# A change to a kernel

A Trainium2 kernel in Tile. Each change is traced through the code before it is run; then its result is given, and at the end why.

## The inputs

From the reference program:

~~~python
D_MODEL = 1024
BATCH = 1
SEQ = 1024
DEPTH = 1
D_RNN = D_MODEL
RNN_BLOCKS = 8
RNN_BLOCK_W = D_RNN // RNN_BLOCKS
CONV_RNN = 4
RG_LRU_C = 8.0
DIFF_HEADS = 4
DIFF_HEAD_DIM = 64
DIFF_QK = DIFF_HEADS * 2 * DIFF_HEAD_DIM
DIFF_WIDTH = DIFF_HEADS * 2 * DIFF_HEAD_DIM
FOX_HEADS = 8
FOX_HEAD_DIM = 64
FOX_WIDTH = FOX_HEADS * FOX_HEAD_DIM
N_BUCKETS = 32
MAX_EXACT = N_BUCKETS // 2
MAX_DISTANCE = 128
Q_BLOCK = 128
D_FF = ((8 * D_MODEL // 3 + 127) // 128) * 128
CONV_FFN = 3
N_BRANCH = 3
EPS = 1e-6
IN_WIDTHS = (D_RNN, D_RNN, DIFF_QK, DIFF_QK, DIFF_WIDTH, FOX_WIDTH, FOX_WIDTH, FOX_WIDTH, FOX_HEADS, N_BRANCH * D_MODEL)
N_IN = int(sum(IN_WIDTHS))
IN_SPLITS = tuple(int(v) for v in np.cumsum(IN_WIDTHS)[:-1])
MIX_WIDTH = 2 * D_MODEL
SSD_WIDTH = MIX_WIDTH // 2
SSD_HEAD_DIM = 64
SSD_HEADS = SSD_WIDTH // SSD_HEAD_DIM
SSD_GROUPS = 2
SSD_HEADS_PER_GROUP = SSD_HEADS // SSD_GROUPS
SSD_STATE = 128
SSD_CONV = 4
SSD_CHUNK = 128
HGRN_WIDTH = MIX_WIDTH // 4
def setup_inputs(seed=0):
    out = dict(first_inputs(seed))
    for name, value in second_inputs(seed + 1).items():
        if name != "x":
            out[name + "_2"] = value
    return out
def setup_inputs(seed=0):
    import zlib
    import numpy as np
    out = dict(_drawn_inputs(seed))
    spreads = {}
    factors = {'rg_b_r': 64.0,
     'rg_b_i': 55.795,
     'diff_lq1': 8.0,
     'diff_subln_g': 4.408,
     'gate_b': 8.0,
     'norm2_g': 4.648,
     'ffn_conv_b': 4.464,
     'ssd_d_2': 2.671}
    for name, (base, spread) in spreads.items():
        noise = np.random.default_rng([zlib.crc32(name.encode()), seed]).standard_normal(out[name].shape)
        drawn = base * np.exp(spread * noise) if base else spread * noise
        out[name] = __import__('jax').numpy.asarray(drawn.astype(out[name].dtype))
    for name, factor in factors.items():
        out[name] = (out[name] * factor).astype(out[name].dtype)
    return out
~~~

## The kernel

This version passes the check below. Parts that the changes do not touch are left out, as marked.

~~~python
import math
from contextlib import ExitStack, contextmanager
from itertools import chain, islice
import numpy as np
import concourse.bass as bass
import concourse.tile as tile
from concourse import mybir
F32 = mybir.dt.float32
F32R = mybir.dt.float32r
I32 = mybir.dt.int32
AF = mybir.ActivationFunctionType
ALU = mybir.AluOpType
AX = mybir.AxisListType
PSUM = bass.MemoryType.PSUM
DRAM = bass.MemoryType.DRAM
P = 128
T = 1024
NT = 8
D = 1024
# ... lines 20 to 31 left out
        return math.trunc(v / q) * q
    a = cut(math.pi / 2, 11)
    b = cut(math.pi / 2 - a, 11)
    return a, b, math.pi / 2 - a - b
def constants():
    i = np.arange(P)
    oh = np.zeros((32, T), np.float32)
    for n in range(T):
        oh[bucket(T - 1 - n), n] = 1.0
    mk = np.zeros((7, P, P), np.int32)
    for lv in range(7):
        b = 64 >> lv
        mk[lv] = (i[:, None] // (2 * b) == i[None, :] // (2 * b)) & (i[:, None] % (2 * b) < b) & (i[None, :] % (2 * b) >= b)
    eye = np.eye(P, dtype=np.float32)
    return {
        "ident": eye,
        "onehot": oh,
        "flip": np.ascontiguousarray(eye[::-1]),
        "cmask": np.where(i[:, None] >= i[None, :], 0.0, 1e30).astype(np.float32),
        "hmask": mk,
        "triu": np.where(i[:, None] <= i[None, :], 0.0, -3e38).astype(np.float32),
    }
class K:
    def __init__(s, tc, I, C, ctx):
        s.tc, s.nc, s.I, s.C, s.ctx = tc, tc.nc, I, C, ctx
        pool = lambda name, bufs, **k: ctx.enter_context(tc.tile_pool(name=name, bufs=bufs, **k))
        s.cst = pool("cst", 1)
        s.small = pool("small", 4)
# ... lines 60 to 84 stand in the diff
        for c in main:
            owed += c * ratio
            while owed > 0:
                got = next(fill, None)
                if got is None:
                    break
                owed -= got
        for _ in fill:
            pass
    def consts(s):
        nc = s.nc
        s.ident = s.cst.tile([P, P], F32, name="ident")
        s.mh = s.cst.tile([P, 1], F32, name="mh")
        nc.gpsimd.memset(s.mh, -0.5)
        s.one = s.cst.tile([P, 1], F32, name="one")
        nc.gpsimd.memset(s.one, 1.0)
    VEC = [
        ("rnn_conv_w", 32), ("rnn_conv_b", 8), ("rg_b_r", 8), ("rg_b_i", 8), ("rg_a", 8),
        ("gate_b", 24), ("diff_subln_g", 1),
        ("ffn_conv_w", 132), ("ffn_conv_b", 44),
        ("ssd_conv_w_2", 48), ("ssd_conv_b_2", 12), ("ssd_norm_w_2", 8), ("hgrn_norm_w_2", 4),
        ("s5_norm_w_2", 4), ("hgrn_lower_bounds_2", 4), ("s5_glu_b_2", 8), ("s5_d_2", 4),
    ]
    def vectors(s, vp):
        nc = s.nc
        rows = sum(r for _, r in s.VEC)
        nb = (rows + P - 1) // P
        s.cv = s.cst.tile([P, nb * P], F32, name="cv")
        s.col = {}
        raw = vp.tile([P, nb, P], F32, name="vraw")
        nc.gpsimd.memset(raw, 0.0)
        at = 0
# ... lines 117 to 128 left out
        for b in range(nb):
            t = s.tt()
# ... lines 131 to 135 left out
    def wload(s, src, shape):
        raw = s.wp.tile(shape, F32, name=s.nm("wr"), tag="wr", bufs=s.NW[0])
        s.nc.sync.dma_start(out=raw, in_=src)
        hi = s.wp.tile(shape, F32R, name=s.nm("wh"), tag="wh", bufs=s.NW[1])
        lo = s.wp.tile(shape, F32R, name=s.nm("wl"), tag="wl", bufs=s.NW[2])
        return s.split(raw, hi, lo, s.weng)
    NW = (3, 4, 4)
    def wc(s, src, c0, n=P):
        return s.wload(src[:, :, c0 : c0 + n], [P, src.shape[1], n])
# ... lines 145 to 159 left out
        ps = ps[:, half * 512 : half * 512 + 512]
# ... lines 161 to 165 left out
    def proj_c(s, ps, w, H, m=P):
# ... lines 167 to 178 left out
    def proj_cy(s, ps, w, H, m=P):
# ... lines 180 to 184 left out
                s.mm(ps[:m, f], a, h[:, k, :], k == 0, False)
                s.mm(ps[:m, f], a, l[:, k, :], False, False)
                s.mm(ps[:m, f], b, h[:, k, :], False, k == nk - 1)
            if k % 2:
                yield 2.6
    def proj_t(s, ps, w, H, t):
        h, l = (H[0], H[2]) if t < 4 else (H[1], H[3])
        c = (t % 4) * P
        for i, (k, whi, wlo) in enumerate(w):
            st, sp = i == 0, i == len(w) - 1
            a, b = h[:, k, c : c + P], l[:, k, c : c + P]
            s.mm(ps, a, whi, st, False)
            s.mm(ps, a, wlo, False, False)
            s.mm(ps, b, whi, False, sp)
    def slot(s, b=False, shape=(P, 8, 512)):
        return (s.hb if b else s.hp).tile(list(shape), F32R, name=s.nm("H"), tag="H")
    def newH(s):
        return [s.slot() for _ in range(4)]
    def rstd(s, ss, n, cols=1):
        nc = s.nc
        v = s.small.tile([P, cols], F32, name=s.nm("var"), tag=f"var{cols}")
        r = s.small.tile([P, cols], F32, name=s.nm("rstd"), tag=f"rstd{cols}")
        nc.gpsimd.tensor_scalar(out=v, in0=ss, scalar1=1.0 / n, scalar2=EPS, op0=ALU.mult, op1=ALU.add)
        for c in range(cols):
            nc.gpsimd.tensor_tensor(out=r[:, c : c + 1], in0=v[:, c : c + 1], in1=s.mh, op=ALU.pow)
        return r
    def to_H(s, xn, H, t, new=None):
# ... lines 212 to 218 stand in the diff
            for k in range(n):
                nc.tensor.transpose(ps[:, k * P : (k + 1) * P], xn[:, (k0 + k) * P : (k0 + k + 1) * P], s.ident)
            ps = ps.rearrange("p (k c) -> p k c", c=P)
            o = hi[:, k0 : k0 + n, c : c + P]
            nc.scalar.activation(o, ps, AF.Copy)
            nc.vector.tensor_tensor(out=lo[:, k0 : k0 + n, c : c + P], in0=ps, in1=o.bitcast(F32), op=ALU.subtract)
    def bcast(s, pool, src, n, name, bufs=1):
        t = pool.tile([P, n], F32, name=s.nm(name), tag=name, bufs=bufs)
        s.nc.sync.dma_start(out=t, in_=src.partition_broadcast(P))
        return t
    def norm(s, xt, G, pool, tag="xn", bufs=2):
        nc = s.nc
        xn = pool.tile([P, D], F32, name=s.nm("xn"), tag=tag, bufs=bufs)
        ss = s.sm("ssq")
        nc.scalar.activation(xn, xt, AF.Square, accum_out=ss)
        r = s.rstd(ss, D)
        nc.vector.scalar_tensor_tensor(out=xn, in0=xt, scalar=r, in1=G, op0=ALU.mult, op1=ALU.mult)
        return xn
    def stage_h1(s, p, bias):
        nc = s.nc
        w_in = s.I["w_in"][0].rearrange("(k p) c -> p k c", p=P)
        H = s.newH()
        G = None
        s.pre = []
        for t in range(NT):
            xt = p.tile([P, D], F32, name=s.nm("x"), tag="x", bufs=4)
            nc.sync.dma_start(out=xt, in_=s.I["x"][0, t * P : (t + 1) * P, :])
            if t == 0:
                nc.sync.dma_start(out=s.ident, in_=s.C["ident"])
                G = s.bcast(p, s.I["norm1_g"][0], D, "g1")
            if t == 4:
                s.pre = [(s.pp(), s.wc(w_in, j * P)) for j in range(2)]
            if t in (4, 5):
                s.proj_h(*s.pre[t - 4], H, 0)
            s.to_H(s.norm(xt, G, p, "xn", 4), H, t, s.tt if t > 4 and t % 2 else s.pp)
            if t in (1, 3):
                next(bias, None)
        for ps, w in s.pre:
            s.proj_h(ps, w, H, 1)
        return H
    def gates(s, p, H, out):
        nc = s.nc
        w_in = s.I["w_in"][0].rearrange("(k p) c -> p k c", p=P)
        gb = s.cst.tile([P, 24], F32, name="gbh")
        nc.vector.tensor_scalar(out=gb, in0=s.cv[:, s.col["gate_b"] : s.col["gate_b"] + 24], scalar1=0.5, scalar2=None, op0=ALU.mult)
        for j in range(24):
            w = s.wc(w_in, 5128 + j * P)
            ps = s.pp()
            yield from s.proj_cy(ps, w, H)
            g = p.tile([P, T], F32, name=s.nm("g"), tag="g", bufs=2)
            nc.scalar.activation(g, ps, AF.Tanh, bias=gb[:, j : j + 1], scale=0.5)
            nc.sync.dma_start(out=out[j], in_=g)
            yield 0.0
    def rnn(s, p, H, out, gates):
        nc = s.nc
        w_in = s.I["w_in"][0].rearrange("(k p) c -> p k c", p=P)
        v = lambda n: p.tile([P, 8], F32, name=n, bufs=1)
        av = s.cv[:, s.col["rg_a"] : s.col["rg_a"] + 8]
        sp = s.softplus(av, -1.0, lambda: p.tile([P, 8], F32, name=s.nm("sp"), tag=s.nm("sp")))
        nsp8, sp8 = v("nsp8"), v("sp8")
        nc.vector.tensor_scalar(out=sp8, in0=sp, scalar1=8.0, scalar2=None, op0=ALU.mult)
        nc.vector.tensor_scalar(out=nsp8, in0=sp, scalar1=-8.0, scalar2=None, op0=ALU.mult)
        gw = []
        for n in ("rg_w_r", "rg_w_i"):
            raw = p.tile([P, 8, P], F32, name=n + "raw", tag="a2", bufs=1)
            nc.sync.dma_start(out=raw, in_=s.I[n][0].rearrange("n c d -> c n d"))
            gw.append(s.split(raw, p.tile([P, 8, P], F32R, name=n + "h", bufs=1), p.tile([P, 8, P], F32R, name=n + "l", bufs=1)))
        big = lambda n, b, dt=F32: p.tile([P, T], dt, name=s.nm(n), tag=n, bufs=b)
        def conv(j):
            if j < 2:
                ps = s.pre[j][0]
            else:
                ps = s.pp()
                s.proj_c(ps, s.wc(w_in, j * P), H)
# ... lines 293 to 299 left out
        def ri(j, x):
            res = []
            for (wh, wl), bias in zip(gw, ("rg_b_r", "rg_b_i")):
                ps = s.pp()
# ... lines 304 to 325 left out
        def gate(j, r, h):
            ps = s.pp()
            s.proj_c(ps, s.wc(w_in, 1024 + j * P), H)
# ... lines 329 to 332 left out
        for g in range(5):
# ... lines 334 to 339 left out
            if g == 0:
                for _ in islice(gates, 5):
                    pass
# ... lines 343 to 371 left out
    def lam_and_bias(s, p, TBd):
# ... lines 373 to 379 left out
        for hf in range(2):
            t = s.tt()
# ... lines 382 to 388 left out
        for h in range(4):
# ... lines 390 to 393 left out
            for hf in range(2):
                t = s.tt()
# ... lines 396 to 411 left out
    def qk(s, p, w, H, scale, tag, res):
        nc = s.nc
        ps = s.pp()
# ... lines 415 to 418 left out
        for c, (r, o) in enumerate((halves, halves[::-1])):
            if l is not None:
                nc.scalar.activation(h[o, c, :], ps[r], AF.Copy, scale=scale)
            nc.scalar.activation(h[r, c, :], ps[r], AF.Copy, scale=scale)
            nc.vector.scalar_tensor_tensor(out=h[o, c, :] if l is None else l[r], in0=ps[r], scalar=scale, in1=h[r, c, :].bitcast(F32), op0=ALU.mult, op1=ALU.subtract)
        res.append((h, l))
    def att_proj(s, p, H, u, R):
        w_in = s.I["w_in"][0].rearrange("(k p) c -> p k c", p=P)
        base, i = (2048, u) if u < 4 else (3584, u - 4)
        res = []
        yield from s.qk(p, s.wc(w_in, base + i * P), H, -0.125, "q", res)
        yield from s.qk(p, s.wc(w_in, base + 512 + i * P), H, 1.0, "k", res)
        q, k = res
        if u % 2 == 0:
            s.V = [p.tile([P, NT, P], F32, name=s.nm("v"), tag="v", bufs=3) for _ in range(2)]
            w = s.wt(w_in, base + 1024 + i * P)
            for t in range(0, NT, 2):
                ps = s.pp()
# ... lines 437 to 452 left out
    def transpose_row(s, pt, w, nk):
        nc = s.nc
        for b0 in range(0, nk // P, 4):
            nb = min(4, nk // P - b0)
            t = s.tt()
            for b in range(nb):
                nc.tensor.transpose(t[:, b * P : b * P + P], w[:, (b0 + b) * P : (b0 + b + 1) * P], s.ident)
            t3 = t.rearrange("p (b c) -> p b c", c=P)
            if b0 == 0:
                nc.scalar.activation(pt[:, b0 : b0 + nb, :], t3[:, :nb, :], AF.Copy)
            else:
                nc.vector.tensor_copy(pt[:, b0 : b0 + nb, :], t3[:, :nb, :])
    def sm(s, n):
        return s.small.tile([P, 1], F32, name=s.nm(n), tag=n)
    def diff_steps(s, p, R, u, tb, nlam, g8, out):
        nc = s.nc
        q, k, v = R[u]
        def first(i, res):
            nk = (i + 1) * P
            E, S = [], []
            for c in range(2):
                ps = s.ss()
# ... lines 475 to 488 left out
        def second(i, e, r0, res):
# ... lines 490 to 492 left out
            o = s.tt()
            for b in range(i + 1):
                nc.tensor.matmul(out=o[:, :P], lhsT=pt[:, b, :], rhs=v[:, b, :], start=b == 0, stop=b == i)
            ob = p.tile([P, P], F32, name=s.nm("ob"), tag="ob", bufs=2)
            ssq = s.sm("ssqo")
            nc.scalar.activation(ob, o[:, :P], AF.Square, scale=r0, accum_out=ssq)
            rs = s.rstd(ssq, P)
            nc.vector.tensor_scalar(out=ob, in0=o[:, :P], scalar1=r0, scalar2=rs, op0=ALU.mult, op1=ALU.mult)
            res += [i, ob]
            yield 0.22 * (i + 1)
        def third(i, ob):
            t = s.tt()
            nc.tensor.transpose(t[:, :P], ob, s.ident)
# ... lines 506 to 525 left out
    def fox_forget(s, p, gp, H, out):
        nc = s.nc
        w_in = s.I["w_in"][0].rearrange("(k p) c -> p k c", p=P)
        ps = s.pp()
        s.proj_c(ps, s.wc(w_in, 5120, 8), H, 8)
# ... lines 531 to 536 left out
        rows = d.rearrange("h (c t) -> (h c) t", t=P)
        nc.sync.dma_start(out=d, in_=z)
        parts = wide()[:64].rearrange("p (n t) -> p n t", t=P)
        at = iter(range(NT))
        take = lambda: parts[:, next(at), :]
        x = take()
        nc.sync.dma_start(out=x, in_=rows)
# ... lines 544 to 550 left out
    def fox_steps(s, p, R, u, mask, csum, out):
# ... lines 552 to 554 left out
        for a in range(2):
            nb = p.tile([P, T], F32, name=s.nm("nb"), tag="nb", bufs=2)
            nc.sync.dma_start(out=nb, in_=csum[(u - 4) * 2 + a].partition_broadcast(P))
            nc.vector.tensor_scalar(out=nb, in0=nb, scalar1=-1.0, scalar2=None, op0=ALU.mult)
            NB.append(nb)
        def first(i, out):
            nk = (i + 1) * P
            res = []
            for a in range(2):
                ps = s.ss()
# ... lines 565 to 577 left out
            out += [i, res]
        def second(i, res, out):
            ob = p.tile([P, P], F32, name=s.nm("ob"), tag="ob", bufs=2)
            pts = []
            for e, _ in res:
                pt = p.tile([P, NT, P], F32, name=s.nm("pt"), tag="pt", bufs=2)
                s.transpose_row(pt, e, (i + 1) * P)
                pts.append(pt)
                yield 0.11 * (i + 1)
            o = s.tt()
            for a, (pt, (_, r0)) in enumerate(zip(pts, res)):
                oa = o[:, a * 64 : a * 64 + 64]
                for b in range(i + 1):
                    nc.tensor.matmul(out=oa, lhsT=pt[:, b, :], rhs=v[:, b, a * 64 : a * 64 + 64], start=b == 0, stop=b == i)
                nc.vector.tensor_scalar(out=ob[:, a * 64 : a * 64 + 64], in0=oa, scalar1=r0, scalar2=None, op0=ALU.mult)
                yield 0.22 * (i + 1)
            out += [i, ob]
        def third(i, ob):
            t = s.tt()
            nc.tensor.transpose(t[:, :P], ob, s.ident)
            yT = p.tile([P, P], F32, name=s.nm("yT"), tag="yT", bufs=2)
            nc.scalar.activation(yT, t[:, :P], AF.Copy)
            nc.sync.dma_start(out=out[:, i * P : i * P + P], in_=yT)
        yield from s.stages(first, second, third)
    def stage_branches(s, YR, YD, YF, G, MR, TBd):
        nc = s.nc
        GATES = (4, 3, 4, 2, 4, 3, 3, 0)
        with ExitStack() as x:
# ... lines 606 to 612 stand in the diff
                    s.vectors(vp)
                    for _ in bias:
                        pass
                gates = s.gates(gp, H, G)
# ... lines 617 to 623 stand in the diff
                g8 = c1.tile([P, 1], F32, name="g8")
                nc.vector.tensor_scalar(out=g8, in0=s.vec("diff_subln_g"), scalar1=1.0 - (0.8 - 0.6 * math.exp(0.0)), scalar2=None, op0=ALU.mult)
                p = x.enter_context(s.tc.tile_pool(name="att", bufs=1))
                s.pend = [None, None]
                R = {}
                for _ in s.att_proj(p, H, 0, R):
                    pass
                for u in range(8):
                    if u < 4:
                        tb = p.tile([P, T], F32, name=s.nm("tb"), tag="nb", bufs=2)
                        nc.sync.dma_start(out=tb, in_=TBd[u])
                        main = s.diff_steps(p, R, u, tb, s.nlam, g8, YD[u])
                    else:
                        main = s.fox_steps(p, R, u, mask, csum, YF[u - 4])
                    if u == 7:
                        main = chain(main, s.behind(), s.behind())
                    def fill():
                        if u == 1:
                            yield s.fox_forget(p, gp, H, csum)
                        if u < 7:
                            yield from s.att_proj(p, H, u + 1, R)
                        yield from islice(gates, 5 * GATES[u])
                        if u == 7:
                            yield from s.merge_rnn(gp, G, YR, YD, MR)
                    n = 10.4 * (GATES[u] + (2 if u < 7 else 8) + (2 if u in (1, 3, 5) else 0) + (1 if u == 1 else 0))
                    s.weave(main, fill(), n / (24.0 if u < 4 else 36.0))
    def merge_rnn(s, p, G, YR, YD, MR):
# ... lines 651 to 659 left out
        for d in range(NT):
            w = s.wc(src, d * P)
            g = big()
            nc.sync.dma_start(out=g, in_=G[d])
            ps = s.pp()
# ... lines 665 to 668 left out
    def load_Y(s, p, Y, bufs):
        y4 = [s.slot(False, (P, 2, 4, 512)) for _ in range(2)]
# ... lines 671 to 677 left out
    def merge(s, p, m, G, MR, Yt, YF, M):
        nc = s.nc
        nk = 4
        for b, wn in enumerate(("w_br_diff", "w_br_fox"), 1):
# ... lines 682 to 686 left out
            for d in range(NT):
                w = s.wc(src, d * P)
                g = p.tile([P, T], F32, name=s.nm("gl"), tag="g", bufs=3)
                nc.sync.dma_start(out=g, in_=G[b * 8 + d])
                if b == 1:
                    nc.sync.dma_start(out=m[:, d, :], in_=MR[d])
                ps = s.pp()
# ... lines 694 to 702 left out
    def wout(s, p, M, x2, H):
# ... lines 704 to 708 left out
        for c in range(2):
            w = s.wt(src, c * 256)
            for t in range(0, NT, 4):
                ps = s.pp().rearrange("p (t c) -> p t c", c=256)
# ... lines 713 to 718 left out
        xn = None
        late = []
        for t in range(NT):
            if t < NT:
                ps = s.pp()
# ... lines 724 to 726 left out
            if t:
                if t % 4 == 1:
                    H[t // 4], H[2 + t // 4] = (s.slot() for _ in range(2))
                if t < NT - 1:
                    s.to_H(xn, H, t - 1)
            if t < NT - 2:
                xn = s.norm(x2[:, t, :], G2, p, "g", 3)
            else:
                late.append(s.norm(x2[:, t, :], G2, s.wp, "wr", s.NW[0]))
            yield 6.1
        s.defer(H, late)
    def defer(s, H, late):
        def rest(new):
            for t, xn in enumerate(late, NT - len(late)):
                s.to_H(xn, H, t, new)
        s.rest = rest
    def stage_ffn(s, H, x2, x3, H3out=True):
# ... lines 744 to 747 left out
        with ExitStack() as x:
            p = x.enter_context(s.tc.tile_pool(name="ff", bufs=2))
# ... lines 750 to 752 left out
            def ups(g):
                act = s.slot(True, (P, 2, 2, T))
                for j in range(2):
                    f = 2 * g + j
                    U = []
                    ws = [(off, s.pp(), s.wc(up, (off + f) * P)) for off in (0, NF)] if f == 0 else []
                    for half in range(2):
                        for _, ps, w in ws:
                            s.proj_h(ps, w, H, half)
                        if ws and not half:
                            s.rest(s.ss)
                    for q, off in enumerate((0, NF)):
                        if ws:
                            ps = ws[q][1]
                        else:
                            ps = s.pp()
                            s.proj_c(ps, s.wc(up, (off + f) * P), H)
# ... lines 770 to 780 left out
            def downs(gs, acts):
# ... lines 782 to 785 left out
                rows, late = [], []
                for t in range(NT):
                    ps = s.ss()
# ... lines 789 to 799 left out
                    if last:
                        if t % 4 == 2:
                            H3[t // 4], H3[2 + t // 4] = (s.slot() for _ in range(2))
                        if t > 1:
                            s.to_H(rows[t - 2], H3, t - 2)
                        xf = s.norm(x2[:, t, :], Gf, p, "u", 4)
                        nc.sync.dma_start(out=x3[t], in_=xf)
                        if t < NT - 2:
                            rows.append(s.norm(xf, Gp, p, "u", 4))
                        else:
                            late.append(s.norm(xf, Gp, s.wp, "wr", s.NW[0]))
# ... lines 811 to 832 left out
    def ts(s, out, a, s1, op0, s2=None, op1=None):
        if op1 is None:
# ... lines 835 to 921 left out
    def s5_prep(s, p):
        nc = s.nc
        I = s.I
        new = lambda n, sh, tag=None: p.tile([P] + sh, F32, name="p_" + n, tag="p_" + (tag or n))
# ... lines 926 to 928 left out
        lr, li = new("lr", [16]), new("li", [16])
        for i, o in enumerate((lr, li)):
            t = s.pp()
# ... lines 932 to 934 left out
        step = new("step", [16])
# ... lines 936 to 938 left out
        br, bi = new("br", [16, 16], "W0"), new("bi", [16, 16], "W1")
        for o, n in ((br, "s5_b_re_2"), (bi, "s5_b_im_2")):
            nc.sync.dma_start(out=o, in_=I[n][0].rearrange("(q g) p h -> (g p) q h", g=2))
        cr, nci = new("cr", [16, 16]), new("nci", [16, 16])
        craw = new("craw", [4, 2, 64], "st")
        for o, n, sign in ((cr, "s5_c_re_2", 1.0), (nci, "s5_c_im_2", -1.0)):
# ... lines 945 to 947 left out
            t = s.pp()
# ... lines 949 to 955 left out
        mag, ang = new("mag", [16]), new("ang", [16])
# ... lines 957 to 961 left out
        PR, PI_ = new("PR", [16, 9]), new("PI", [16, 9])
        tm = new("tm", [16, 9])
# ... lines 964 to 974 left out
        f1, f2 = new("f1", [16]), new("f2", [16])
        for i in range(9):
            a, b = (new(n, [16], t) for n, t in zip((f"ph{i}", f"pi{i}"), (("nr", "den"), ("t1", "cor"), (None, None))[min(i, 2)]))
# ... lines 978 to 985 left out
        TB = [[new(f"T{k}{j}", [16, n]) for j in range(2)] for k, n in enumerate((16, 8))]
# ... lines 987 to 994 left out
        nr, den, cor, coi, t1 = (new(n, [16]) for n in ("nr", "den", "cor", "coi", "t1"))
# ... lines 996 to 1010 left out
        bbr, bbi = new("bbr", [16, 16]), new("bbi", [16, 16])
        tb = new("tb", [16, 16], "tw")
        bq = lambda X: X.unsqueeze(2).to_broadcast([P, 16, 16])
        s.cmul(bbr, bbi, bq(cor), bq(coi), br, bi, tb)
        zero = new("zero", [7 * 16], "tw")
# ... lines 1016 to 1019 left out
        def products(part):
# ... lines 1021 to 1027 left out
            CA = [p.tile([P, 2, 9, 16], F32, name=s.nm("p_CA"), tag=f"p_CA{j}") for j in range(2)]
# ... lines 1029 to 1038 left out
        W, CA = products(0)
        yield 0.3
        for part in range(8):
# ... lines 1042 to 1045 left out
            t = s.pp()
# ... lines 1047 to 1052 left out
            t = s.pp()
# ... lines 1054 to 1059 left out
            TC = [p.tile([P, 2, 8, 16], F32, name=s.nm("p_TC"), tag=f"p_W{j}") for j in range(2)]
# ... lines 1061 to 1070 left out
            if part < 7:
                W, CA = products(part + 1)
            yield 0.3
            yield 0.3
    def s5_core(s, p, H, YH, YL):
        nc = s.nc
        w_in = s.I["w_in_2"][0].rearrange("(k p) c -> p k c", p=P)
# ... lines 1078 to 1080 left out
        def front(i):
            ps = s.pp()
            w = s.wc(w_in, 4624 + i * P)
# ... lines 1084 to 1098 left out
        def core(i, UT):
            G, CA, TC = four("G", [2, 4, P], "GK", 2), four("CA", [2, 4, P], "CA"), four("TC", [2, 4, P], "TC")
            for o, d in ((G, s.s5G), (CA, s.s5CA), (TC, s.s5T)):
                nc.sync.dma_start(out=o, in_=d[i])
            xx = [s.tt(), s.tt()]
            for q in range(4):
                for g2 in range(2):
                    r = slice(g2 * 64, g2 * 64 + 64)
                    for j in range(2):
                        nc.tensor.matmul(out=xx[j][r, q * P : q * P + P], lhsT=G[:, j, q, r], rhs=UT[:, 2 * q + g2, :], start=True, stop=True)
# ... lines 1109 to 1131 left out
        def back(i, UT, KI, CA, S):
            ysb = four("ysb", [8, P], "a", 3)
            for g2 in range(2):
                t = s.tt()
# ... lines 1136 to 1167 left out
    def s5_gate(s, H, gate):
        w_in = s.I["w_in_2"][0].rearrange("(k p) c -> p k c", p=P)
        for c in range(2):
            w = s.wt(w_in, 5136 + c * 256)
            for t in range(0, NT, 2):
                ps = s.tt().rearrange("p (t c) -> p t c", c=256)
# ... lines 1174 to 1177 left out
    def s5_glu(s, p, gate, YH, YL, MIX):
        nc = s.nc
        I = s.I
# ... lines 1181 to 1184 left out
        for t in range(NT):
            ps = s.pp()
# ... lines 1187 to 1198 left out
            ss = s.sm("ssq")
            nc.scalar.activation(v[:, 512:], v[:, :512], AF.Square, accum_out=ss)
            r = s.rstd(ss, 512)
            nc.vector.scalar_tensor_tensor(out=v[:, :512], in0=v[:, :512], scalar=r, in1=W5, op0=ALU.mult, op1=ALU.mult)
            nc.sync.dma_start(out=MIX[t][:, 1536:2048], in_=v[:, :512])
    def stage_hgrn(s, H, MIX):
        nc = s.nc
        I = s.I
        w_in = I["w_in_2"][0].rearrange("(k p) c -> p k c", p=P)
        with ExitStack() as x:
            c1 = x.enter_context(s.tc.tile_pool(name="hgc", bufs=1))
            p = x.enter_context(s.tc.tile_pool(name="hg", bufs=1))
# ... lines 1211 to 1225 left out
            def front(hd):
                ps = s.pp()
                s.proj_c(ps, s.wc(w_in, 2576 + hd * P), H)
# ... lines 1229 to 1231 left out
                ps = s.pp()
                s.proj_c(ps, s.wc(w_in, 3088 + hd * P), H)
# ... lines 1234 to 1242 left out
            def values(hp):
                out = []
                for c0, func in ((3600, AF.Copy), (4112, AF.Silu)):
                    w = s.wt(w_in, c0 + hp * 256)
                    dst = p.tile([P, NT, 256], F32, name=s.nm("vg"), tag=f"vg{c0}", bufs=s.nvg)
                    for t in range(NT):
                        ps = s.pp()
# ... lines 1250 to 1255 left out
            def levels(hd):
# ... lines 1257 to 1259 left out
                for c in range(0, NT, 4):
                    t = s.tt()
# ... lines 1262 to 1266 left out
                for lv in range(7):
# ... lines 1268 to 1277 left out
                    for c in range(0, NT, 4):
                        t = s.tt()
# ... lines 1280 to 1284 left out
            def across(hd):
                q, k, cum, A = QK.pop(hd)
# ... lines 1287 to 1297 left out
                for c in range(0, NT, 4):
                    t = s.tt()
# ... lines 1300 to 1303 left out
                ob = p.tile([P, NT, P], F32, name=s.nm("ob"), tag="ob")
                S = None
                for c in range(NT):
                    vc = V[:, c, :]
                    o = s.tt()
# ... lines 1309 to 1311 left out
                    if c < NT - 1:
                        st = s.tt()
# ... lines 1314 to 1320 left out
                    ss = s.sm("ssq")
                    nc.scalar.activation(ob[:, c, :], o[:, :P], AF.Square, accum_out=ss)
                    r = s.rstd(ss, P)
                    nc.vector.scalar_tensor_tensor(out=ob[:, c, :], in0=o[:, :P], scalar=r, in1=GS[:, c, :], op0=ALU.mult, op1=ALU.mult)
                    yield 0.8
                nc.sync.dma_start(out=MIX[:, :, 1024 + hd * P : 1024 + hd * P + P].rearrange("t p d -> p t d"), in_=ob)
            s.nvg = 1
            for _ in front(0):
                pass
            z = s.ssd_z(p, H, s.z_d)
            for _ in islice(z, 6):
                pass
            s.weave(levels(0), values(0), 42.0 / 16)
            s.weave(across(0), front(1), 21.0 / 7)
            s.weave(levels(1), chain(front(2), s.ssd_dt(p, H, s.CL, s.CD, s.ac_d)), 31.0 / 16)
            s.weave(across(1), islice(z, 6), 15.0 / 7)
            s.weave(levels(2), values(1), 42.0 / 16)
            s.weave(across(2), front(3), 21.0 / 7)
            s.weave(levels(3), islice(z, 8), 21.0 / 16)
            s.weave(across(3), z, 12.0 / 7)
    def ssd_z(s, p, H, z_d):
        w_in = s.I["w_in_2"][0].rearrange("(k p) c -> p k c", p=P)
        for c in range(4):
            w = s.wt(w_in, c * 256)
            for t in range(NT):
                ps = s.pp()
# ... lines 1347 to 1349 left out
                s.nc.sync.dma_start(out=z_d[t][:, c * 256 : c * 256 + 256], in_=zt)
                yield 2.6
    def ssd_xbc(s, p, H, xs_d, bc_d, bt_d):
        nc = s.nc
        w_in = s.I["w_in_2"][0].rearrange("(k p) c -> p k c", p=P)
        for j in range(12):
            ps = s.pp()
            w = s.wc(w_in, 1024 + j * P)
# ... lines 1358 to 1370 left out
            if j >= 8:
                nc.sync.dma_start(out=bc_d[:, :, j - 8, :].rearrange("c p t -> p c t"), in_=xc.rearrange("p (c t) -> p c t", t=P))
            if j < 10:
                xt = p.tile([P, NT, P], F32, name=s.nm("sxt"), tag="sxt", bufs=2)
                for c in range(0, NT, 4):
                    t = s.tt()
                    for q in range(4):
                        nc.tensor.transpose(t[:, q * P : q * P + P], xc[:, (c + q) * P : (c + q + 1) * P], s.ident)
                    nc.scalar.activation(xt[:, c : c + 4, :], t.rearrange("p (a b) -> p a b", b=P), AF.Copy)
                o = xs_d[:, :, j * P : j * P + P] if j < 8 else bt_d[:, :, (j - 8) * P : (j - 7) * P]
                nc.sync.dma_start(out=o.rearrange("t p d -> p t d"), in_=xt)
            yield 11.0
    def ssd_dt(s, p, H, CL, CD, ac_d):
        nc = s.nc
        w_in = s.I["w_in_2"][0].rearrange("(k p) c -> p k c", p=P)
        new = lambda n, sh: p.tile(sh, F32, name="dt_" + n)
        ps = s.pp()
        s.proj_c(ps, s.wc(w_in, 2560, 16), H, 16)
        z16 = new("z16", [16, T])
# ... lines 1390 to 1392 left out
        z = new("z", [P, P])
        nc.sync.dma_start(out=z, in_=zd)
        col = new("col", [16, 2])
        nc.sync.dma_start(out=col[:, 0:1], in_=s.I["ssd_dt_bias_2"].rearrange("o h -> h o"))
        nc.sync.dma_start(out=col[:, 1:2], in_=s.I["ssd_a_log_2"].rearrange("o h -> h o"))
        rep = new("rep", [16, 16, NT])
        nc.vector.tensor_copy(rep, s.ident[:16, :16].unsqueeze(2).to_broadcast([16, 16, NT]))
        t = s.tt()
        nc.tensor.matmul(out=t[:, :2], lhsT=rep.rearrange("p h c -> p (h c)"), rhs=col, start=True, stop=True)
        ba = new("ba", [P, 2])
        nc.vector.tensor_copy(ba, t[:, :2])
        a = new("a", [P, 1])
# ... lines 1405 to 1407 left out
        dt = s.softplus(z, 1.0, lambda: new(s.nm("sp"), [P, P]))
        ac, de, ea = new("ac", [P, P]), new("de", [P, P]), new("ea", [P, P])
        s.ts(de, dt, a, ALU.mult)
        nc.vector.tensor_tensor_scan(ac, s.one.to_broadcast([P, P]), de, 0.0, ALU.mult, ALU.add)
        nc.sync.dma_start(out=ac_d, in_=ac)
# ... lines 1413 to 1415 left out
        t = s.tt()
        for i, X in enumerate((dt, ac, de, ea)):
            nc.tensor.transpose(t[:, i * P : i * P + P], X, s.ident)
        nc.vector.tensor_copy(CL.rearrange("p i c -> p (i c)"), t)
        nc.vector.tensor_copy(z, ea[:, P - 1 : P].to_broadcast([P, P]))
        t = s.tt()
        nc.tensor.matmul(out=t[:, :P], lhsT=z, rhs=s.ident, start=True, stop=True)
        nc.vector.tensor_copy(CD, t[:, :P])
        yield 8.0
    def ssd_chunks(s, p, CL, CD, ac_d, xs_d, z_d, bc_d, bt_d, MIX):
        nc = s.nc
        I = s.I
        big = lambda n, b: p.tile([P, 1024], F32, name=s.nm(n), tag=n, bufs=b)
        hc = lambda X: X.rearrange("p (h c) -> p h c", c=NT)
        col = lambda i, c, n: hc(CL[:, i, :])[:, :, c].unsqueeze(2).to_broadcast([P, 16, n])
        h3 = lambda X, n: X.rearrange("p (h n) -> p h n", n=n)
        cs = {}
        def load(c):
            BC = p.tile([P, 4, P], F32, name=s.nm("sBC"), tag="sBC", bufs=2)
            nc.sync.dma_start(out=BC, in_=bc_d[c])
            M = p.tile([P, 16, P], F32, name=s.nm("sM"), tag="sM", bufs=2)
            nc.sync.dma_start(out=M, in_=ac_d.rearrange("(h c) t -> c h t", c=NT)[c].partition_broadcast(P))
            xs, zt = big("sxs", 2), big("szt", 2)
            nc.sync.dma_start(out=xs, in_=xs_d[c])
            Bt = p.tile([P, 256], F32, name=s.nm("sBt"), tag="sBt", bufs=2)
            nc.sync.dma_start(out=Bt, in_=bt_d[c])
            nc.sync.dma_start(out=zt, in_=z_d[c])
            return M, BC, xs, Bt, zt
        def bc(BC):
            t = s.tt()
# ... lines 1446 to 1450 left out
        def prep(c, SC, M, BC, xs, Bt, zt):
            for h in range(16):
                nc.vector.scalar_tensor_tensor(out=M[:, h, :], in0=M[:, h, :], scalar=hc(CL[:, 1, :])[:, h, c : c + 1], in1=tri, op0=ALU.add, op1=ALU.min)
# ... lines 1454 to 1464 left out
        d16 = s.bcast(p, I["ssd_d_2"][0], 16, "sd")
# ... lines 1466 to 1470 left out
        for c in range(NT):
# ... lines 1472 to 1474 left out
            yd = s.ss()
# ... lines 1476 to 1482 left out
            if c:
                yo = s.ss()
# ... lines 1485 to 1493 left out
            if c < NT - 1:
                st = s.ss()
# ... lines 1496 to 1500 left out
                else:
                    nc.gpsimd.tensor_tensor(out=h3(H2, 64), in0=h3(Hs, 64), in1=hc(CD)[:, :, c].unsqueeze(2).to_broadcast([P, 16, 64]), op=ALU.mult)
# ... lines 1503 to 1506 left out
            ss = s.small.tile([P, 2], F32, name=s.nm("ssq2"), tag="ssq2")
            for g in range(2):
                nc.scalar.activation(zt[:, g * 512 : g * 512 + 512], y[:, g * 512 : g * 512 + 512], AF.Square, accum_out=ss[:, g : g + 1])
            r = s.rstd(ss, 512, 2)
# ... lines 1511 to 1513 left out
            nc.sync.dma_start(out=MIX[c][:, 0:1024], in_=y)
            s.ssd_done = c + 1
            yield 0.0
    def mix_rows(s, p, MIX, k0, ts, Mx):
        for t in ts:
            assert k0 or t < s.ssd_done
            row = p.tile([P, D], F32, name=s.nm("mrow"), tag="mrow", bufs=2)
            s.nc.sync.dma_start(out=row, in_=MIX[t][:, k0 * P : k0 * P + D])
            if t % 4 == 0:
                Mx[t // 4], Mx[2 + t // 4] = (s.slot() for _ in range(2))
            s.to_H(row, Mx, t)
            yield 0.9
    def out_part(s, p, MIX, acc_d, Mx2):
        src = s.I["w_out_2"][0].rearrange("(k p) c -> p k c", p=P)
        Mx = [None] * 4
        for c in range(4):
            w = s.wt(src[:, 8:16, :], c * 256)
            for t in range(0, NT, 2):
                if c == 0:
                    yield from s.mix_rows(p, MIX, 8, (t, t + 1), Mx)
                if c == 3 and t >= 4:
                    yield from s.mix_rows(p, MIX, 0, (t - 4, t - 3), Mx2)
                ps = s.tt().rearrange("p (t c) -> p t c", c=256)
                for q in range(2):
                    s.proj_t(ps[:, q, :], w, Mx, t + q)
                o = p.tile([P, 2, 256], F32, name=s.nm("ao"), tag="ao", bufs=2)
                s.nc.scalar.activation(o, ps, AF.Copy)
                s.nc.sync.dma_start(out=acc_d[t : t + 2, :, c * 256 : c * 256 + 256].rearrange("t p c -> p t c"), in_=o)
                yield 5.2
        yield from s.mix_rows(p, MIX, 0, range(4, 7), Mx2)
    def stage_out(s, p, MIX, acc_d, x3, out, Mx):
        nc = s.nc
        src = s.I["w_out_2"][0].rearrange("(k p) c -> p k c", p=P)
        acc = p.tile([P, NT, D], F32, name="oacc", bufs=1)
        def first(c, w, ts):
            for t in ts:
                ps = s.tt().rearrange("p (t c) -> p t c", c=256)
                for q in range(2):
                    s.proj_t(ps[:, q, :], w, Mx, t + q)
                o = acc[:, t : t + 2, c * 256 : c * 256 + 256]
                s.add(o, ps, o)
        w = [s.wt(src[:, 0:8, :], c * 256) for c in (0, 1)]
        for t in range(NT):
            nc.sync.dma_start(out=acc[:, t, :], in_=acc_d[t])
        Gp = s.bcast(p, s.I["post_norm_w_2"][0], D, "gpost")
        for ts in ((0, 2), (4,), (6,)):
            for c in range(2):
                first(c, w[c], ts)
            if ts[0] == 0:
                for _ in s.mix_rows(p, MIX, 0, (7,), Mx):
                    pass
        w = [s.wt(src[:, 0:8, :], c * 256) for c in (2, 3)]
        for t in range(NT):
            xt = p.tile([P, D], F32, name=s.nm("x3"), tag="x3", bufs=2)
            nc.sync.dma_start(out=xt, in_=x3[t])
            ps = s.tt()
            for c in range(2):
                s.proj_t(ps[:, c * 256 : c * 256 + 256], w[c], Mx, t)
            s.add(acc[:, t, 512:], ps, acc[:, t, 512:])
            y = p.tile([P, D], F32, name=s.nm("oy"), tag="oy", bufs=2)
            ss = s.sm("ssq")
            nc.scalar.activation(y, acc[:, t, :], AF.Square, accum_out=ss)
            r = s.rstd(ss, D)
            nc.vector.scalar_tensor_tensor(out=y, in0=acc[:, t, :], scalar=r, in1=Gp, op0=ALU.mult, op1=ALU.mult)
            s.add(y, y, xt)
            nc.sync.dma_start(out=out[t], in_=y)
    def block1(s, X3):
        YR = s.scratch("yr_d", [8, P, T])
        YD = s.scratch("yd_d", [4, P, T])
        YF = s.scratch("yf_d", [4, P, T])
        G = s.scratch("g_d", [24, P, T])
        MR = s.scratch("mr_d", [8, P, T])
        TBd = s.scratch("tb_d", [4, P, T])
        pool = lambda n, b=1: s.tc.tile_pool(name=n, bufs=b)
        s.stage_branches(YR, YD, YF, G, MR, TBd)
# ... lines 1589 to 1601 stand in the diff
        xs_d = s.scratch("xs_d", [NT, P, 1024])
        s.z_d = s.scratch("z_d", [NT, P, 1024])
        bc_d = s.scratch("bc_d", [NT, P, 4, P])
        bt_d = s.scratch("bt_d", [NT, P, 256])
# ... lines 1606 to 1612 stand in the diff
                    with pool("s5") as p:
                        core = s.s5_core(p, H, YH, YL)
                        with pool("sx") as px:
                            xbc = s.ssd_xbc(px, H, xs_d, bc_d, bt_d)
                            next(core)
                            next(xbc)
                            s.rest(s.tt)
                            s.weave(islice(core, 13), xbc, 132.0 / 142)
                        pg = late.enter_context(s.tc.tile_pool(name="s5gt", bufs=1, side="right"))
                        gate = pg.tile([P, NT, 512], F32, name="s5gate")
                        s.weave(core, s.s5_gate(H, gate), 42.0 / 40)
                    with pool("s5g") as p:
                        s.s5_glu(p, gate, YH, YL, MIX)
# ... lines 1626 to 1641 stand in the diff
        s.s5_scratch()
        H = s.block1(X3)
        s.block2(H, X3, out)
NAMES = """x norm1_g w_in rnn_conv_w rnn_conv_b rg_w_r rg_b_r rg_w_i rg_b_i rg_a diff_lq1 diff_lk1 diff_lq2 diff_lk2
diff_subln_g rel_bias fox_b_f gate_b w_br_rnn w_br_diff w_br_fox w_out norm2_g ffn_up ffn_conv_w ffn_conv_b ffn_down
final_g pre_norm_w_2 post_norm_w_2 w_in_2 w_out_2 ssd_conv_w_2 ssd_conv_b_2 ssd_dt_bias_2 ssd_a_log_2 ssd_d_2
ssd_norm_w_2 hgrn_lower_bounds_2 hgrn_norm_w_2 s5_lambda_re_2 s5_lambda_im_2 s5_log_step_2 s5_b_re_2 s5_b_im_2
s5_c_re_2 s5_c_im_2 s5_d_2 s5_glu_w_2 s5_glu_b_2 s5_norm_w_2""".split()
def kernel(**inputs):
    import concourse.bacc as bacc
    from concourse.bass_utils import run_bass_kernel_spmd
    nc = bacc.Bacc("TRN2", target_bir_lowering=False, num_devices=1)
    arrays, I, C = {}, {}, {}
    for group, src in ((I, {n: inputs[n] for n in NAMES}), (C, constants())):
        for name, a in src.items():
            a = np.ascontiguousarray(a)
            full = ("in_" if group is I else "const_") + name
            arrays[full] = a
            group[name] = nc.dram_tensor(full, a.shape, mybir.dt.from_np(a.dtype), kind="ExternalInput").ap()
    out = nc.dram_tensor("out_0_dram", (1, T, D), F32, kind="ExternalOutput").ap()
    with tile.TileContext(nc) as tc:
        with ExitStack() as ctx:
            K(tc, I, C, ctx).run(out[0].rearrange("(t p) d -> t p d", p=P))
    r = run_bass_kernel_spmd(nc, [arrays], core_ids=[0])
    return r.results[0]["out_0_dram"]
~~~

## The check

Each version is built for the chip and then run in the instruction-level simulator with its race detector on. The run must end, and the outputs must be finite and agree with the reference within bounds. A version can fail by a data race, a semaphore race, a deadlock, NaN or inf, wrong values, a read of memory that it has not written, or a refusal by the build. The simulator fills memory that was never written with NaN and refuses most reads of bytes that still belong to an earlier tile. Tile gives a tile its slot at its first write; tiles of one tag take their slots in the order in which the code first writes them, while other ready work may be reordered; a deadlock over slots is found when the kernel is built. The race detector takes semaphore waits and drains, with what follows from them, as order. Queue order serves between TensorE's matmuls and transposes, except in the row-tile case below; on another engine it does not order a compute instruction's write after an earlier compute instruction's read, whatever the distance. It also counts as data races, when nothing orders them, two engines on one PSUM bank and 32-partition quadrant, reads included; two matmuls from different row tiles of one tiling mode into one bank and quadrant; and two Pool instructions in which different Q7 cores both read or both write the same 16 partitions, the cores being counted from each operand's start partition. A wait on an engine's compute instruction covers its earlier compute instructions. Most reads of SBUF or PSUM bytes last written under another tensor's name are refused, padding included.

## Change 1, to the kernel above

~~~diff
--- before.py
+++ after.py
@@ -60,25 +60,37 @@
         s.wp = pool("wp", 4)
         s.hp = pool("hp", 4)
         s.dram = pool("dram", 1, space=DRAM)
-        s.n = 0
-        s.weng = None
+        s.lower = pool("lower", 1, space=PSUM)
+        s.n = s.npp = 0
+        s.weng = s.single = None
+        s.rows = s.pp
     def nm(s, base):
         s.n += 1
         return f"{base}_{s.n}"
     def scratch(s, name, shape):
         return s.dram.tile(shape, F32, name=name, tag=name)
     @contextmanager
-    def banks(s, pp, ss, tt):
-        assert 2 * pp + 2 * ss + tt <= 8
-        s.nb = {"pp": pp, "ss": ss, "tt": tt}
-        with s.tc.tile_pool(name=s.nm("psum"), bufs=1, space=PSUM) as s.psum:
+    def banks(s, ss, tt):
+        assert 2 * ss + tt <= 4
+        with s.tc.tile_pool(name=s.nm("psum"), bufs=1, space=PSUM) as s.upper:
+            s.nss, s.ntt, s.lend = ss, tt, 0
             yield
+    def pair(s, pool, tag, n):
+        return pool.tile([P, 1024], F32, name=s.nm(tag), tag=tag, bufs=n)
     def pp(s):
-        return s.psum.tile([P, 1024], F32, name=s.nm("pp"), tag="pp", bufs=s.nb["pp"])
+        s.npp += 1
+        return s.pair(s.lower, "pp", 2) if s.npp % (2 + s.lend) < 2 else s.ss()
     def ss(s):
-        return s.psum.tile([P, 1024], F32, name=s.nm("ss"), tag="ss", bufs=s.nb["ss"])
+        return s.pair(s.upper, "ss", s.nss) if s.nss else s.pair(s.lower, "pp", 2)
     def tt(s):
-        return s.psum.tile([P, 512], F32, name=s.nm("tt"), tag="tt", bufs=s.nb["tt"])
+        if s.single is not None:
+            if not s.single:
+                ps = [s.pp(), s.pp()]
+                s.single = [None] * 4 + [p[:, h * 512 : h * 512 + 512] for p in ps for h in range(2)]
+            t = s.single.pop(0)
+            if t is not None:
+                return t
+        return s.upper.tile([P, 512], F32, name=s.nm("tt"), tag="tt", bufs=s.ntt)
     @staticmethod
     def weave(main, fill, ratio):
         owed = 0.0
@@ -212,7 +224,7 @@
         nc = s.nc
         hi, lo = (H[0], H[2]) if t < 4 else (H[1], H[3])
         c = (t % 4) * P
-        new = new or (s.pp if s.nb["pp"] else s.tt)
+        new = new or s.rows
         n = 4 if new == s.tt else 8
         for k0 in range(0, 8, n):
             ps = new()
@@ -606,7 +618,8 @@
             gp = x.enter_context(s.tc.tile_pool(name="gt", bufs=2))
             csum = s.scratch("csum", [8, T])
             pool = lambda n, b=1: s.tc.tile_pool(name=n, bufs=b)
-            with s.banks(3, 0, 2):
+            with s.banks(1, 2):
+                s.lend = 1
                 with pool("h1", 2) as p, pool("vecs") as vp, pool("lamb") as lp:
                     bias = s.lam_and_bias(lp, TBd)
                     H = s.stage_h1(p, bias)
@@ -617,7 +630,7 @@
                 with pool("rnn") as p:
                     for _ in s.rnn(p, H, YR, gates):
                         pass
-            with s.banks(2, 1, 2):
+                s.lend = 0
                 c1 = x.enter_context(s.tc.tile_pool(name="attc", bufs=1))
                 mask = c1.tile([P, P], F32, name="cmask")
                 nc.sync.dma_start(out=mask, in_=s.C["cmask"])
@@ -1589,13 +1602,14 @@
         with ExitStack() as x:
             s.hb = x.enter_context(pool("hb", 2))
             acc = x.enter_context(pool("x2p", 1)).tile([P, NT, T], F32, name="acc")
-            with s.banks(4, 0, 0):
+            with s.banks(2, 0):
+                s.lend = 2
                 M, H = [None] * 4, [None] * 4
                 with pool("s5p", 1) as sp, pool("mg", 1) as p:
                     s.weng = s.nc.gpsimd
                     s.weave(chain(s.merge(p, acc, G, MR, s.Yd, YF, M), s.wout(p, M, acc, H)), s.s5_prep(sp), 11 / 125.0)
-            s.weng = None
-            with s.banks(2, 2, 0):
+                s.weng = None
+                s.lend = 0
                 return s.stage_ffn(H, acc, X3)
     def block2(s, H, X3, out):
         MIX = s.scratch("mix_d", [NT, P, 2 * D])
@@ -1606,7 +1620,7 @@
         s.ac_d = s.scratch("ac_d", [P, P])
         acc_d = s.scratch("acc_d", [NT, P, D])
         pool = lambda n: s.tc.tile_pool(name=n, bufs=1)
-        with s.banks(2, 0, 4):
+        with s.banks(0, 4):
             with pool("s5y") as yp:
                 YH, YL = (yp.tile([P, 4, T], F32R, name=n) for n in ("s5yh", "s5yl"))
                 with ExitStack() as late:
@@ -1626,16 +1640,18 @@
             c1 = s.ctx.enter_context(pool("sdc"))
             s.CL, s.CD = c1.tile([P, 4, P], F32, name="sCL"), c1.tile([P, P], F32, name="sCD")
             s.stage_hgrn(H, MIX)
-        Mx = [None] * 4
-        with s.banks(0, 2, 4), pool("ob") as po:
-            with pool("sd") as p:
-                ssd = s.ssd_chunks(p, s.CL, s.CD, s.ac_d, xs_d, s.z_d, bc_d, bt_d, MIX)
-                fill = s.out_part(po, MIX, acc_d, Mx)
-                for _ in islice(fill, 6):
-                    pass
-                s.weave(ssd, fill, 84.0 / 59)
-        with s.banks(0, 0, 8), pool("ot") as p:
-            s.stage_out(p, MIX, acc_d, X3, out, Mx)
+            Mx = [None] * 4
+            s.rows = s.tt
+            with pool("ob") as po:
+                with pool("sd") as p:
+                    ssd = s.ssd_chunks(p, s.CL, s.CD, s.ac_d, xs_d, s.z_d, bc_d, bt_d, MIX)
+                    fill = s.out_part(po, MIX, acc_d, Mx)
+                    for _ in islice(fill, 6):
+                        pass
+                    s.weave(ssd, fill, 84.0 / 59)
+            s.single = []
+            with pool("ot") as p:
+                s.stage_out(p, MIX, acc_d, X3, out, Mx)
     def run(s, out):
         X3 = s.scratch("x3_d", [NT, P, D])
         s.consts()
~~~

### Trace

1. The hunks, in order.
- `__init__` opens a persistent PSUM pool `lower`, sets `s.npp = 0`, `s.single = None` and `s.rows = s.pp`.
- `banks(ss, tt)` now opens only an `upper` pool of at most 4 banks and sets `s.lend = 0`.
- `pp` counts calls and sends each to `lower` tag "pp" (2 pairs) or to `ss()`.
- `ss` uses `upper` tag "ss", or `lower` when `nss` is 0. `tt` uses `upper`, or a list of singles.
- `to_H` takes `s.rows` by default.
- `stage_branches`: `banks(3, 0, 2)` becomes `banks(1, 2)` with `lend = 1`; the attention part keeps the same pool with `lend = 0`.
- `block1`: `banks(2, 0)` with `lend = 2`, then `lend = 0` for the FFN.
- `block2`: one `banks(0, 4)` covers everything; `s.rows = s.tt` before the SSD part, `s.single = []` before `stage_out`.

2. Space. A pair is 1024 fp32, 4 KiB, two banks. `lower` has 2 pairs, which is 4 banks. `upper` holds 1 pair and 2 singles (4 banks) in the branches, 2 pairs (4) in `block1`, and 4 singles (4) in `block2`. The Trainium skill's PSUM page gives 8 banks of 2 KiB per partition, so each phase fits exactly.

3. Attributes. Is `s.lend` read before it is set? `pp` reads it, and only `banks` and its bodies set it. `consts` allocates no PSUM, and the first printed `pp` call comes from `stage_h1`, inside `banks(1, 2)`. At that point `lend` is 1 and `npp` is still 0.

4. The selection with `lend = 1`: `s.npp % 3 < 2` gives `lower` for residues 0 and 1, and `ss()` for residue 2. Before the change one tag had three interchangeable pairs. Now a tile with residue 2 can live only in the single "ss" pair, so every tile held for long has to be looked at.

5. `stage_h1` holds two. Its calls, with `to_H` making one `new()` call per row tile when `new` is `s.pp` (`n` is 8, so `range(0, 8, 8)` makes one trip):
- t=0: npp 1, residue 1, lower.
- t=1: npp 2, residue 2, ss. Then `next(bias, None)`.
- t=2: npp 3, residue 0, lower.
- t=3: npp 4, residue 1, lower. Then `next(bias, None)`.
- t=4: `s.pre` makes two calls. `pre[0]` is npp 5, residue 2, ss. `pre[1]` is npp 6, residue 0, lower. `proj_h(*s.pre[0], H, 0)` first writes `pre[0]`. `to_H` is npp 7, residue 1, lower.
- t=5: `proj_h` first writes `pre[1]`; `to_H` gets `s.tt`, which does not count since `single` is None.
- t=6: `t % 2` is 0, so `s.pp`: npp 8, residue 2, ss.
- t=7: `s.tt`.

6. Is the "ss" pair free for npp 8? Its first user, npp 2, is released once the copies of row tile 1 have read it, and `pre[0]` then takes the slot. After the loop stands `for ps, w in s.pre: s.proj_h(ps, w, H, 1)`, which writes the second half of that same tile, and `conv(0)` in `rnn` reads it through `ps = s.pre[j][0]`. So `pre[0]` keeps the slot from its t=4 write past the end of `stage_h1`. With `nss` 1 there is no other "ss" slot.

7. Can `pre[0]` finish without row tile 6? Half 1 covers output columns 512 to 1023, the tokens of row tiles 4 to 7. `to_H` for t >= 4 writes `hi, lo = H[1], H[3]` at columns `(t % 4) * P`; for t=6 that is 256 to 383. The body of `proj_h` is partly left out, but its half slice of 512 and the matching use in `proj_t` (`H[1], H[3]` for t >= 4) leave half 1 reading `H[1]` and `H[3]` whole. Those columns are written by the `activation` and `tensor_tensor` that read the npp 8 tile, and that tile's first write is the t=6 transpose. The circle is: transposes of t=6 need the "ss" slot; the slot needs `pre[0]` released; `pre[0]` needs its half-1 matmuls; these need the t=6 copies; those need the transposes.

8. Could reordering help? Tiles of one tag are first written in code order, and `pre[0]` precedes npp 8. Even the reverse order would not be available to the scheduler. Free lower slots cannot serve either, because tag and pool were fixed by the `pp()` call.

9. Could unseen calls shift the residues? `lam_and_bias` advances after t=1 and t=3, and its printed allocations are `s.tt()`; parts of it are left out. Between npp 5 and npp 8 no bias step runs, so `pre[0]` and the t=6 tile always share a residue. The printed calls put that residue at 2. In the old code `banks(3, 0, 2)` left one of three pairs circulating while two were held, which served t=4 and t=6.

10. Remaining places. In attention, `lend = 0` gives 2 lower pairs, 1 "ss", 2 "tt", the earlier split of 2, 1, 2. In `block1`, `lend = 2` spreads calls over 2 lower and 2 upper pairs by turns, and the FFN then has 2 and 2 as before.

11. `stage_ffn` calls `s.rest(s.ss)` with two held `ws` tiles from `pp`. With `lend` 0 both are lower, and the rest goes to the two upper pairs, so nothing there waits in a circle.

12. `block2`: `ssd_chunks` takes `yd`, `yo`, `st` from `s.ss()`, which with `nss` 0 is lower with 2 pairs, the number it had. `to_H` in `mix_rows` sees `s.rows == s.tt`; bound methods of one object compare equal, so `n` is 4 and a 512-wide tile is enough.

13. `stage_out` with `single = []`: the first `tt` allocates two pairs through `pp`, then pops four None (upper singles) and four 512-wide halves. Each half is one full bank, so a matmul group with its first-matmul clear touches only its own bank. The two halves of a pair share a release, and their consumers follow closely. No fault appears here.

14. Weighing: the circle of step 7 is met in the first stage and does not depend on timing, since slot and data dependencies close it on every schedule. No race or wrong number comes before it, because the slot cycle is found while the kernel is being built. The forecast is a deadlock over the "ss" slot at row tile 6 of `stage_h1`. The remaining doubt lies in left-out lines that might call `pp` before t=4.

Verdict before the run: it deadlocks (chance of passing: 5 in 100).

### Result

The version deadlocked.

~~~text
DeadlockException: Deadlock detected!
Tile ss_75_369 (needed by I-370, InstMatmult from kernel.py::232) is waiting for a slot of tag 'ss' of pool 'psum_1' (bufs=1); all of that tag's slots are held by ss_50_254.
Tile wh_126_724 (needed by I-726, InstActivation from kernel.py::164) is waiting for a slot of tag 'wh' of pool 'wp' (bufs=4); all of that tag's slots are held by wh_105_563, wh_119_660, wh_52_257, wh_56_264.
Tile wr_152_958 (needed by I-959, InstDMACopy from kernel.py::150) is waiting for a slot of tag 'wr' of pool 'wp' (bufs=3); all of that tag's slots are held by wr_125_722, wr_136_804, wr_140_862.
If the tiles on a line above must be live at the same time, raise bufs= for their tag or give some of them another tag.
  line 1678, in kernel: with tile.TileContext(nc) as tc:
~~~

## Trying a fix

Step 7 found it: `ss_50_254` is `pre[0]`, holding the one "ss" slot of pool `psum_1`, and `ss_75_369` is row tile 6's transpose target at I-370. The `wh_126_724` and `wr_152_958` lines likely show later weight loads queued behind this circle.

~~~diff
--- before.py
+++ after.py
@@ -260,8 +260,8 @@
                 G = s.bcast(p, s.I["norm1_g"][0], D, "g1")
             if t == 4:
-                s.pre = [(s.pp(), s.wc(w_in, j * P)) for j in range(2)]
+                s.pre = [(s.pair(s.lower, "pp", 2), s.wc(w_in, j * P)) for j in range(2)]
             if t in (4, 5):
                 s.proj_h(*s.pre[t - 4], H, 0)
-            s.to_H(s.norm(xt, G, p, "xn", 4), H, t, s.tt if t > 4 and t % 2 else s.pp)
+            s.to_H(s.norm(xt, G, p, "xn", 4), H, t, s.pp if t < 4 else s.tt if t > 4 and t % 2 else s.ss)
             if t in (1, 3):
                 next(bias, None)
~~~

Both held projections now own the two lower pairs, while row tiles 4 and 6 use "ss" one after the other and 5 and 7 use singles, so the circle is gone. The printed calls leave `npp` at 4, so `rnn` likely starts on "ss", then lower, where `conv(0)` has likely freed a pair. Space is unchanged. The risk is an unprinted `pp` call in `rnn` or a fault the deadlock hid in the merged PSUM phases. Chance of passing: 83 in 100.

The patched version passed the check.

The pass confirms that keeping the two `pre` tiles in `lower` and sending t=4 and t=6 to `s.ss` breaks the circle, and the later phases pass too; the patched version was not run on a chip. It cures the fault. It gives up the counter's choice for these four tiles, with lending kept elsewhere. What the try says of `rnn` and of the queued weight loads rests on left-out lines.

## Why change 1 failed

The rule that decides the case is that a tag's slot passes on only when its holder is released; free slots of another tag do not help. It comes from the message and the stated Tile behaviour. Before the change `banks(3, 0, 2)` gave one tag three interchangeable pairs, so with two held the third still circulated.

On a chip. The build stops while the instructions are being ordered, so no program exists and nothing reaches a chip.

The trace in hindsight. Steps 5 to 7 decided it, and they hold: they count the calls and find the circle. Step 7 rested partly on the left-out body of `proj_h`, and step 9 on left-out lines of `lam_and_bias`. The message settles that `pre[0]` took tag "ss", as the printed calls gave. Step 13 on `single = []`, step 11 on the FFN and step 12 on the SSD part name no fault, and the patched version keeps those lines and passes. The trace did not follow the `rnn` stage under `lend = 1`; the pass shows no fault there in the patched version.

To carry over. When one tag's slots are split over two pools picked by a call counter, list which pool and tag each long-held tile gets. Then check that every later tile of that tag which the held tile's last use waits for still has a slot.
